# A change to a kernel

A Trainium2 kernel in Tile. Each change is traced through the code before it is run; then its result is given, and at the end why.

## The inputs

From the reference program:

~~~python
D_MODEL = 1024
BATCH = 1
SEQ = 512
DEPTH = 2
POOL_GROUPS = 4
POOL_WINDOWS = (2, 4, 8, 16)
POOL_WIDTH = 3 * D_MODEL // 8
POOL_GROUP_DIM = POOL_WIDTH // POOL_GROUPS
CONV_WIDTH = 3 * D_MODEL // 8
HEAD_DIM = 64
DIL_CONFIGS = ((128, 1), (512, 4), (2048, 16))
HEADS_PER_GROUP = 4
ATTN_HEADS = HEADS_PER_GROUP * len(DIL_CONFIGS)
ATTN_WIDTH = ATTN_HEADS * HEAD_DIM
ATTN_OUT_WIDTH = HEADS_PER_GROUP * HEAD_DIM
ROT_DIM = HEAD_DIM // 4
ROPE_THETA = 500000.0
QUERY_BLOCK = 128
N_BRANCHES = 3
IN_SPLITS = (POOL_WIDTH, CONV_WIDTH, CONV_WIDTH, CONV_WIDTH, ATTN_WIDTH, ATTN_WIDTH, ATTN_WIDTH, N_BRANCHES * D_MODEL)
IN_WIDTH = POOL_WIDTH + 3 * CONV_WIDTH + 3 * ATTN_WIDTH + N_BRANCHES * D_MODEL
MEM_LEN = 256
MEM_HEADS = 4
MEM_HEAD_DIM = D_MODEL // 8
MEM_WIDTH = MEM_HEADS * MEM_HEAD_DIM
D_FF = ((8 * D_MODEL // 3 + 127) // 128) * 128
CONV_K = 3
RMS_EPS = 1e-6
GRID_W = 64
CTX_LEN = 256
ROPE_THETA_2 = 10000.0
ROPE_FREQS = HEAD_DIM // 4
A_HEADS = 8
def setup_inputs(seed=0):
    out = dict(first_inputs(seed))
    for name, value in second_inputs(seed + 1).items():
        if name != "x":
            out[name + "_2"] = value
    return out
def setup_inputs(seed=0):
    import zlib
    import numpy as np
    out = dict(_drawn_inputs(seed))
    spreads = {}
    factors = {'b_mod_2': 2.853,
     'norm_g_2': 4.641,
     'qk_norm_a_2': 8.0,
     'diff_lambda_2': 5.485,
     'diff_subln_2': 8.0,
     'sink_c_2': 8.0,
     'rpb_d_2': 8.0}
    for name, (base, spread) in spreads.items():
        noise = np.random.default_rng([zlib.crc32(name.encode()), seed]).standard_normal(out[name].shape)
        drawn = base * np.exp(spread * noise) if base else spread * noise
        out[name] = __import__('jax').numpy.asarray(drawn.astype(out[name].dtype))
    for name, factor in factors.items():
        out[name] = (out[name] * factor).astype(out[name].dtype)
    return out
~~~

## The kernel

This version passes the check below. Parts that the changes do not touch are left out, as marked.

~~~python
import math
from contextlib import ExitStack
import numpy as np
import concourse.bass as bass
import concourse.tile as tile
from concourse import mybir
from concourse.masks import make_identity
F32 = mybir.dt.float32
F32R = mybir.dt.float32r
BF16 = mybir.dt.bfloat16
I32 = mybir.dt.int32
AF = mybir.ActivationFunctionType
ALU = mybir.AluOpType
AX = mybir.AxisListType.X
PSUM = bass.MemoryType.PSUM
DRAM = bass.MemoryType.DRAM
P = 128
D = 1024
T = 512
NB = T // P
KD = D // P
EPS = 1e-6
NEG = -1e30
POOLW = 384
GATE0 = 4 * 384 + 3 * 768
MEM = 256
# ... lines 27 to 33 stand in the diff
    return ap.rearrange("p (i r) -> p r i", r=NB)
def block_view(ap):
    return ap.rearrange("p (r i) -> p r i", r=NB)
def blk(b):
    return slice(b * P, (b + 1) * P)
def drain(gen):
    for _ in gen:
        pass
class Act(list):
    ready = None
    def at(self, k, b):
        return tuple(z[:, blk(b)] for z in self[k])
    def block(self, b):
        if self.ready is not None:
            self.ready(b)
def chain(*gens):
    for g in gens:
        yield from g
def mix(main, fills, ahead=0.0):
    fills = list(fills)
    b = 0.0
    while b < ahead:
        b += next(fills[0][0], ahead)
    a = b = 0.0
    for c in main:
        a += c
        while fills and b < fills[0][1] * a:
            d = next(fills[0][0], None)
            if d is None:
                fills.pop(0)
# ... lines 64 to 66 left out
class Core:
    def __init__(self, nc, tc, es, I):
        self.nc, self.tc, self.I = nc, tc, I
        pool = lambda name, **kw: es.enter_context(tc.tile_pool(name=name, bufs=1, **kw))
        self.cp = pool("const")
        self.wp = pool("wstream")
        self.ap = pool("acts")
        self.sp = pool("small")
# ... lines 75 to 81 left out
        self.zero = self.cp.tile([P, 1], F32, name="zero")
        nc.vector.memset(self.zero, 0.0)
        self.evac = 0
        self.bg = None
# ... lines 86 to 91 left out
    def pe(self, us):
# ... lines 93 to 97 left out
        if self.bg is not None and self.clk >= self.next_tick and not self.hold_bg:
            self.next_tick = self.clk + CONFIG["tick"] / 10
            with self.tc.high_priority(offset=-CONFIG["bg"]):
                next(self.bg, None)
    def defer(self, us, key, fn):
        self.later.append((self.clk + us, key, fn))
    def need(self, key):
        while True:
            z = next((z for z in self.later if z[1][:len(key)] == key), None)
# ... lines 107 to 111 left out
        a = Act((hl[0][:, k], hl[1][:, k]) for k in range(KD))
        a.ready = lambda b: self.need((hl[2], b))
        return a
    def key(self, name):
        self.n_key += 1
        return f"{name}{self.n_key}"
    def ps1(self, n=512):
        return self.pp.tile([P, n], F32, tag="mm", name="mm", bufs=CONFIG["mm"])
    def ps2(self):
        return self.pp.tile([P, 1024], F32, tag="wide", name="wide", bufs=CONFIG["wide"])
    def t4(self, n=1024, dt=F32):
        return self.ap.tile([P, n], dt, tag="t4", name="t4", bufs=CONFIG["t4"])
    def a4(self, shape, dt=F32):
        return self.ap.tile([P] + list(shape), dt, tag="a4", name="a4", bufs=CONFIG["a4"])
    def pair(self, n=T):
        t = self.a4([2, n], F32R)
        return t[:, 0], t[:, 1]
    def hT(self):
        h = self.ap.tile([P, KD, T], F32R, tag="hTh", name="hTh", bufs=1)
        l = self.ap.tile([P, KD, T], F32R, tag="hTl", name="hTl", bufs=1)
        return h, l, self.key("h")
    def cT(self):
        a = self.ap.tile([P, 2, KD, CTX], F32R, tag="acc", name="acc", bufs=1)
        return a[:, 0], a[:, 1], self.key("c")
    def acc(self, shape):
        return self.ap.tile([P] + list(shape), F32, tag="acc", name="acc", bufs=1)
    def sm(self, n=1):
        return self.sp.tile([P, n], F32, tag=f"sm{n}", name=f"sm{n}", bufs={1: 16, 2: 12}.get(n, 6))
    def dram(self, shape):
        self.n_dram += 1
        return self.dp.tile(shape, F32, name=f"dr{self.n_dram}")
    def row(self, src):
        t = self.a4([src.shape[-1]])
        self.nc.sync.dma_start(out=t, in_=src.to_broadcast([P, src.shape[-1]]))
        return t
    def load(self, src):
        t = self.a4([D])
        self.nc.sync.dma_start(out=t, in_=src)
        return t
    def w(self, *args):
        with self.tc.high_priority(offset=CONFIG["wp"]):
            return self.w_piece(*args)
    def w_piece(self, src, k0, nk, c0, ncol, pairs=False):
        nc = self.nc
        raw = self.wp.tile([P, nk, ncol], F32, tag="wraw", name="wraw", bufs=CONFIG["raw"])
        if pairs and k0 < 4:
            for e in range(2):
                r0 = 256 * e + 64 * k0
                nc.sync.dma_start(out=raw[64 * e:64 * e + 64],
                                  in_=src[r0:r0 + 64 * nk, c0:c0 + ncol].rearrange("(k p) n -> p k n", p=64))
        else:
            nc.sync.dma_start(
                out=raw, in_=src[k0 * P:(k0 + nk) * P, c0:c0 + ncol].rearrange("(k p) n -> p k n", p=P)
            )
        h = self.wp.tile([P, nk, ncol], F32R, tag="wh", name="wh", bufs=CONFIG["w"])
        nc.scalar.copy(h, raw)
        l = self.wp.tile([P, nk, ncol], F32R, tag="wl", name="wl", bufs=CONFIG["w"])
        nc.vector.tensor_sub(l, raw, as32(h))
        return h, l
    def mm3(self, out, L, R, first, last):
        mm = self.nc.tensor.matmul
        mm(out, L[0], R[0], start=first, stop=False)
        mm(out, L[0], R[1], start=False, stop=False)
        mm(out, L[1], R[0], start=False, stop=last)
    def split(self, h, l, src, scale=1.0):
        nc = self.nc
        if scale == 1.0:
            nc.scalar.copy(h, src)
            nc.vector.tensor_sub(l, src, as32(h))
        else:
            nc.scalar.activation(h, src, AF.Copy, scale=scale)
            nc.vector.scalar_tensor_tensor(l, src, scale, as32(h), op0=ALU.mult, op1=ALU.subtract)
    def rstd(self, parts):
        nc = self.nc
        n = parts[0].shape[-1]
        v = self.sm(n)
        if len(parts) == 2:
            nc.vector.tensor_scalar(v, parts[0], parts[1], EPS, op0=ALU.add, op1=ALU.add)
        else:
            nc.vector.tensor_scalar(v, parts[0], EPS, None, op0=ALU.add)
        r = self.sm(n)
        nc.gpsimd.tensor_tensor(r, v, self.mhalf.to_broadcast([P, n]) if n > 1 else self.mhalf, op=ALU.pow)
        return r
    def sq(self, src, n=D):
        ss = self.sm()
        self.nc.scalar.activation(self.junk[:, :src.shape[-1]], src, AF.Square, scale=n ** -0.5, accum_out=ss)
        return ss
    def prenorm(self, x, g, hT, b, d, shift=None):
# ... lines 200 to 203 left out
        for s in cs:
            nc.vector.scalar_tensor_tensor(xs[:, s], x[:, s], r, g[:, s], op0=ALU.mult, op1=ALU.mult)
# ... lines 206 to 208 left out
        def later():
            pt = self.ps2()
            pv = pt.rearrange("p (k t) -> p k t", k=KD)
            for k in range(KD):
                nc.tensor.transpose(pt[:, blk(k)], xs[:, blk(k)], self.ident)
            for i in range(2):
                o = [z[i] if isinstance(z, list) else z[:, 4 * i:4 * i + 4] for z in hT[:2]]
                self.split(o[0][:, :, blk(b)], o[1][:, :, blk(b)], pv[:, 4 * i:4 * i + 4])
        self.defer(CONFIG["d_" + d] / 10, (hT[2], b), later)
# ... lines 218 to 221 left out
    def postnorm(self, x, parts):
        r = self.rstd([p[1] for p in parts])
        for i, (y, _) in enumerate(parts):
            z = x[:, i * 512:(i + 1) * 512]
            self.nc.vector.scalar_tensor_tensor(z, y, r, z, op0=ALU.mult, op1=ALU.add)
    def postnorm2(self, x, ys, g):
        t = self.t4()
        cs = (slice(0, 512), slice(512, 1024))
        self.postnorm(x, [self.gained(y, g[:, s], t[:, s]) for y, s in zip(ys, cs)])
    def fm(self, src, col, act, n=T):
        w = self.w(src, 0, KD, col, P)
        ps = self.ps1(n)
        self.fm_into(ps, w, act, 0, n)
        return ps
    def fm_into(self, ps, w, act, a, b):
        for t in range(a // P, (b + P - 1) // P):
            act.block(t)
        for k in range(KD):
            self.mm3(ps[:, a:b], (w[0][:, k], w[1][:, k]), (act[k][0][:, a:b], act[k][1][:, a:b]), k == 0, k == KD - 1)
            if (k + 1) % CONFIG["sf"] == 0:
                self.pe((b - a) * 3 * CONFIG["sf"] / 2370)
# ... lines 243 to 245 left out
    def halves(self, ws, act):
        pss = [self.ps1() for _ in ws]
        self.hold = True
        for a, b in ((0, 256), (256, 512)):
            for w, ps in zip(ws, pss):
# ... lines 251 to 253 left out
    def tm_into(self, ps, ws, act, b):
# ... lines 255 to 257 left out
        for k in range(nk):
            wh, wl = ws[k // kpp]
            self.mm3(ps, act.at(k, b), (wh[:, k % kpp], wl[:, k % kpp]), k == 0, k == nk - 1)
            if (k + 1) % CONFIG["st"] == 0 or k == nk - 1:
                self.pe(ps.shape[-1] * 3 * (k % CONFIG["st"] + 1) / 2370)
# ... lines 263 to 265 left out
    def tm(self, src, c0, n, acts, evac, between=None, ws=None):
        ws = ws or self.tm_w(src, KD, c0, n)
        for i, (act, blocks, base) in enumerate(acts):
# ... lines 269 to 272 left out
            for b in range(blocks):
                ps = self.ps1(n)
# ... lines 275 to 277 left out
    def softmax2(self, p, S, nmx, den, n):
        nc = self.nc
        v3 = lambda z: z.rearrange("p (b k) -> p b k", b=2)
        nc.vector.tensor_reduce(nmx, v3(S[:, :2 * n]), axis=AX, op=ALU.max, negate=True)
        for i in range(2):
            z = slice(i * n, (i + 1) * n)
            nc.scalar.activation(p[:, z], S[:, z], AF.Exp, bias=nmx[:, i:i + 1], scale=1.0, accum_out=den[:, i:i + 1])
        nc.vector.reciprocal(den, den)
        nc.vector.tensor_mul(v3(p), v3(p), den.rearrange("p (b o) -> p b o", o=1).to_broadcast([P, 2, n]))
    def pair_scores(self, S, segs):
        for c0, n, q, k in segs:
            for i, j in ((0, 0), (0, 1), (1, 0)):
                for e in range(2):
                    z = slice(64 * e, 64 * e + 64)
                    self.nc.tensor.matmul(S[e][:, c0:c0 + n], q[i][z], k[j][z], start=i == 0 and j == 0, stop=i == 1)
    def neg_min(self, out, S, add, acc, start=3e38):
        self.nc.vector.tensor_tensor_reduce(out=out, in0=S, in1=add, scale=-1.0, scalar=start, op0=ALU.add, op1=ALU.min, accum_out=acc)
# ... lines 295 to 299 left out
    def exp2(self, p, nmx, extra=None):
        nc = self.nc
        den = self.sm(2)
# ... lines 303 to 315 left out
    def keys_T(self, ps, n):
        nc = self.nc
        todo = [p[:, blk(m)] for p in ps for m in range(n)]
        out, held = [], []
        for a in range(0, len(todo), 8):
            part = todo[a:a + 8]
            pT = self.t4(len(part) * P)
            held.append(pT)
            for b in range(0, len(part), 4):
                z = part[b:b + 4]
                pt = self.ps1(len(z) * P)
                for i, t in enumerate(z):
                    nc.tensor.transpose(pt[:, blk(i)], t, self.ident)
                o = pT[:, b * P:(b + len(z)) * P]
                if (self.evac >> ((a + b) // 4)) & 1:
                    nc.vector.tensor_copy(o, pt)
                else:
                    nc.scalar.copy(o, pt)
            out += [pT[:, blk(i)] for i in range(len(part))]
        return [out[i * n:(i + 1) * n] for i in range(len(ps))], held
# ... lines 336 to 349 left out
    def pipe(self, units, lag=1, order=0):
# ... lines 351 to 355 left out
        def behind(n):
# ... lines 357 to 359 left out
            if wait and len(wait) >= n:
                _, _, _, t, v = wait.pop(0)
# ... lines 362 to 366 left out
        for u in units:
# ... lines 368 to 378 left out
            wait.append(u)
# ... lines 380 to 397 left out
    ], axis=1)
# ... lines 399 to 415 left out
    for _ in range(n):
# ... lines 417 to 422 left out
def rope1_tables(core, pos, inv):
# ... lines 424 to 435 left out
    parts = iter(range(4))
# ... lines 437 to 448 left out
    for rep in range(2):
# ... lines 450 to 455 left out
        terms = sorted(
            [(c * u, t, c) for t, u in ((hi, 2.0 ** 20), (mid, 2.0 ** 10), (q, 1.0)) for c in C],
            key=lambda z: -z[0],
        )
        for _, t, c in terms:
# ... lines 461 to 470 left out
class Block1:
# ... lines 472 to 474 left out
        nc, I, cp = self.c.nc, self.c.I, self.c.cp
# ... lines 476 to 610 left out
    def attend(self):
# ... lines 612 to 616 left out
        units = []
        po, qs = {}, {}
        order = [(hp, r) for hp in range(2) for r in range(NB)]
        def prep(i):
            if i < len(order):
                hp, r = order[i]
                t = c.t4(768, F32R).rearrange("p (z g t) -> p z g t", z=2, g=3)
                c.split(t[:, 0], t[:, 1], q[r].rearrange("p (g h) t -> p h g t", h=2)[:, hp])
                qs[i] = t
        for i, (hp, r) in enumerate(order):
            st = {}
            def s(i=i, hp=hp, r=r, st=st):
                if i == 0:
                    prep(0)
                t = qs.pop(i)
                S = [c.ps2(), c.ps2()]
                segs = []
                for g in range(3):
                    k = kT[hp][g] if g == 0 else tuple(z[:, blk(r)] for z in kT[hp][g])
                    segs.append(((0, 512, 640)[g], (512, 128, 128)[g], (t[:, 0, g], t[:, 1, g]), k))
                c.pair_scores(S, segs)
                p = [c.t4(768), c.t4(768)]
                mx = c.sm(2)
                for e in range(2):
                    c.neg_min(p[e], S[e][:, :768], self.mask[:, r], mx[:, e:e + 1])
                st["m"] = c.exp2(p, mx)
                st["p"] = p
                prep(i + 1)
            def t(st=st):
                st["pT"], _ = c.keys_T(st["p"], 6)
# ... lines 647 to 677 left out
        c, nc, I = self.c, self.c.nc, self.c.I
# ... lines 679 to 697 left out
        for q, ps in zip(self.mq, c.fm_halves(c.I["w_mq"][l], [j * P for j in range(4)], act)):
            nc.scalar.activation(q, ps, AF.Copy, scale=128 ** -0.5)
    def mem_attend(self, done):
# ... lines 701 to 704 left out
        units = []
        po = {}
        for r in range(NB):
            for j in (0, 2):
                st = {}
                def s(r=r, j=j, st=st):
                    S = c.ps2()
                    p, nmx, den = c.t4(2 * MEM), c.sm(2), c.sm(2)
                    for i in range(2):
                        nc.tensor.matmul(S[:, i * MEM:(i + 1) * MEM], self.mq[j + i][:, blk(r)], kT[:, j + i], start=True, stop=True)
                    c.softmax2(p, S, nmx, den, MEM)
                    st["p"] = p
                def t(st=st):
                    (st["pT"],), _ = c.keys_T([st["p"]], 4)
# ... lines 719 to 756 left out
    def ffn(self, l, act, gpost, finish, early):
# ... lines 758 to 798 left out
        def emit_down(ci):
            ks = chunks[ci]
# ... lines 801 to 832 left out
    def run(self, finish_last, early_last):
        c, nc, I = self.c, self.c.nc, self.c.I
        src = [I["x"].rearrange("(i r) d -> i r d", r=NB)[:, r] for r in range(NB)]
        hT = c.hT()
        with c.tc.high_priority(offset=1000):
# ... lines 838 to 846 left out
        for l in range(2):
# ... lines 848 to 892 left out
            done = []
# ... lines 894 to 924 left out
        self.blocks = blocks
# ... lines 926 to 930 left out
        self.blocks = blocks
# ... lines 932 to 937 left out
CTX = 256
NCB = CTX // P
HALF = slice(0, 64), slice(64, 128)
KEYS = T + CTX
# ... lines 942 to 969 left out
class Mod:
    def __init__(self, core):
        self.c = core
    done = 0
# ... lines 974 to 977 left out
        c, nc, I = self.c, self.c.nc, self.c.I
# ... lines 979 to 983 left out
        self.raw = c.dram([2, 2, 6 * D])
# ... lines 985 to 1031 left out
        ps = c.ps1()
        for i, (acc, _) in enumerate(rows):
# ... lines 1034 to 1036 left out
        for i, (_, dst) in enumerate(rows):
# ... lines 1038 to 1062 left out
class Block2:
    def __init__(self, core, mod):
        self.c, self.m = core, mod
    def consts(self):
        c, nc, I = self.c, self.c.nc, self.c.I
# ... lines 1068 to 1094 left out
        sm = c.sm(2)
        nc.vector.tensor_reduce(sm, pr, axis=AX, op=ALU.add)
        nc.scalar.activation(sm, sm, AF.Exp)
        lam0 = 0.8 - 0.6
        self.nlam = take(1)
# ... lines 1100 to 1120 left out
        nc.scalar.activation(qe(sq), eq, AF.Square, scale=0.125)
# ... lines 1122 to 1126 left out
        nc.vector.tensor_reduce(ss, v3(sq), axis=AX, op=ALU.add)
# ... lines 1128 to 1144 left out
    def to_T(self, t, dsts, scale, key):
# ... lines 1146 to 1157 left out
        c.defer(CONFIG["d_head"] / 10, (key,), later)
    def q_dst(self, dst, b):
        if b < NB:
            return [(0, 2, dst[0][0][:, :, blk(b)]), (2, 4, dst[0][1][:, :, blk(b)])]
        return [(0, 4, dst[1][:, :, blk(b - NB)])]
    def proj_a(self, l, xa, ca, ctx_q):
# ... lines 1164 to 1168 left out
        Q = [c.a4([2, T]) for _ in range(2)], (c.a4([4, CTX]) if ctx_q else None)
        def ev_q(b, ps):
# ... lines 1171 to 1174 left out
            nc.scalar.copy(t.rearrange("p (q e d) -> p e q d", e=2, d=64),
# ... lines 1176 to 1179 left out
        xs, cs = (xa, NB, 0), (ca, NCB, NB)
        yield from c.tm(src, 0, 512, [cs, xs] if ctx_q else [xs], ev_q)
        k = c.a4([KEYS], F32R), c.a4([KEYS], F32R)
        v = c.a4([NB + NCB, P])
        def k_out(b):
            return lambda pv: c.split(k[0][:, blk(b)], k[1][:, blk(b)], pv[:, 0])
        def ev_kv(b, ps):
            nc.scalar.copy(v[:, b], ps[:, 128:256])
# ... lines 1188 to 1191 left out
            nc.scalar.copy(t, ps[:, :128])
# ... lines 1193 to 1195 left out
        yield from c.tm(src, 512, 256, [xs, cs], ev_kv)
        self.A = Q, k, v
    def proj_b(self, xa, ca):
        c, nc = self.c, self.c.nc
        src = c.I["w_in2"][0]
        xs, cs = (xa, NB, 0), (ca, NCB, NB)
        qb = [c.a4([2, T]) for _ in range(2)], c.a4([4, CTX])
        def ev(b, ps, dsts, scale):
            t = c.t4(512)
            nc.scalar.copy(t, ps)
            if b < NB:
                self.rope(t, 8, b)
            self.to_T(t, dsts, scale, "B")
        yield from c.tm(src, 768, 512, [xs, cs], lambda b, ps: ev(b, ps, self.q_dst(qb, b), 0.125))
        kx, kc = [c.a4([2, T]) for _ in range(2)], c.a4([4, CTX])
        yield from c.tm(src, 1280, 512, [xs, cs], lambda b, ps: ev(
            b, ps, [(0, 2, kx[0][:, :, blk(b)]), (2, 4, kx[1][:, :, blk(b)])] if b < NB else [(0, 4, kc[:, :, blk(b - NB)])], 1.0))
        vb = [c.a4([2, 512]) for _ in range(3)]
        yield from c.tm(src, 1792, 512, [xs, cs], lambda b, ps: nc.scalar.copy(vb[b // 2][:, b % 2], ps))
        c.need(("B",))
        K = [c.ap.tile([P, 4, KEYS], F32R, tag=z, name=z, bufs=1) for z in ("hTh", "hTl")]
        for i in range(2):
            c.split(K[0][:, 2 * i:2 * i + 2, :T], K[1][:, 2 * i:2 * i + 2, :T], kx[i])
        c.split(K[0][:, :, T:], K[1][:, :, T:], kc)
        self.B = qb, K, vb
    def proj_d(self, xa, ca):
        c, nc = self.c, self.c.nc
        src = c.I["w_in2"][1]
        vd = [c.a4([2, 512]) for _ in range(3)]
        yield from c.tm(src, 1792, 512, [(xa, NB, 0), (ca, NCB, NB)], lambda b, ps: nc.scalar.copy(vd[b // 2][:, b % 2], ps))
        q2 = [c.a4([2, T]) for _ in range(2)]
        for m in range(4):
            ps = c.fm(src, 768 + m * P, xa)
            nc.scalar.activation(q2[m // 2][:, m % 2], ps, AF.Copy, scale=0.125)
            yield 5.2
        kx = [c.pair() for _ in range(4)]
        kc = [c.a4([4, CTX], F32R) for _ in range(2)]
        kd = [(kx[m], (kc[0][:, m], kc[1][:, m])) for m in range(4)]
        ws = []
        for i, (act, n) in enumerate(((xa, T), (ca, CTX))):
            for m in range(4):
                if i == 0:
                    ws.append(c.w(src, 0, KD, 1280 + m * P, P))
                ps = c.ps1(n)
# ... lines 1240 to 1245 left out
    def ktiles(self, b):
        return list(range(NB + NCB)) if b < NB else list(range(NB, NB + NCB))
    def gqa_units(self, outs, cost, soft, vrange, avail):
# ... lines 1249 to 1251 left out
        units, qs = [], {}
        def prep(kt):
            if kt < 4:
                qs[kt] = c.split_t4([Q[0][kt // 2][:, kt % 2]], T)
        for kt in range(4):
            po = {}
            for b in range(NB):
                st = {}
                def s(kt=kt, b=b, st=st):
                    if kt == 0 and b == 0:
                        prep(0)
                    *st["p"], st["m"] = soft(kt, b, [c.ps2(), c.ps2()], [z[:, blk(b)] for z in qs[kt]], k)
                    if b == 1:
                        prep(kt + 1)
                def t(st=st):
                    p, n = st["p"]
                    st["pT"], st["t"] = c.keys_T(p, n)
                def v(kt=kt, b=b, po=po, st=st):
                    if b == 0:
                        po["t"] = c.ps1()
                    c.pv(po["t"][:, blk(b)], st["pT"], [[va[:, m, HALF[e]] for m in vrange(b)] for e in range(2)])
                    if b == NB - 1:
                        f = outs(kt)
                        c.split(f[0], f[1], po["t"])
                        if kt == 3:
                            avail.append("first")
                units.append((cost, s, lambda st=st: st["m"](), t, v))
        return units
    def attend_a(self, outs, avail):
        c, nc = self.c, self.c.nc
        def soft(kt, b, S, q, k):
            c.pair_scores(S, [(0, T, q, [z[:, :T] for z in k]), (T, CTX, q, [z[:, T:] for z in k])])
            p = [c.t4(KEYS), c.t4(KEYS)]
            return p, KEYS // P, c.exp2(p, c.out_neg(p, S, KEYS))
        return self.gqa_units(outs, 4.0, soft, self.ktiles, avail)
    def attend_actx(self, outs):
        c, nc = self.c, self.c.nc
        Q, k, va = self.A
        units = []
        for kt in range(4):
            st = {}
            def s(kt=kt, st=st):
                q = c.split_t4([Q[1][:, kt]], CTX)
                S = [c.ps2(), c.ps2()]
                c.pair_scores(S, [(i * CTX, CTX, [z[:, blk(i)] for z in q], [z[:, T:] for z in k]) for i in range(NCB)])
                st["p"] = [c.t4(2 * CTX), c.t4(2 * CTX)]
                for e in range(2):
                    c.softmax2(st["p"][e], S[e], c.sm(2), c.sm(2), CTX)
            def t(st=st):
                st["pT"], _ = c.keys_T(st["p"], 4)
            def v(kt=kt, st=st):
                po = c.ps1(CTX)
                vs = [[va[:, NB + m, HALF[e]] for m in range(NCB)] for e in range(2)]
                for i in range(NCB):
                    c.pv(po[:, blk(i)], [z[2 * i:2 * i + 2] for z in st["pT"]], vs)
# ... lines 1307 to 1372 stand in the diff
        def scale():
            nc.vector.tensor_mul(rd, rd, r)
            for h in range(4):
                nc.vector.scalar_tensor_tensor(t[:, blk(h)], po[:, blk(h)], rd[:, h:h + 1], self.subln,
                                               op0=ALU.mult, op1=ALU.mult)
            c.defer(CONFIG["d_sub"] / 10, (key, i), later)
        def later():
            pt = c.ps1()
            for h in range(4):
                nc.tensor.transpose(pt[:, blk(h)], t[:, blk(h)], c.ident)
            c.split(*outs(i), pt.rearrange("p (h t) -> p h t", h=4))
            if done is not None:
                done.append(b)
        c.defer(CONFIG["d_ss"] / 10, (key, i), scale)
    def attend_c(self, outs, avail):
        c, nc = self.c, self.c.nc
        def rng(b):
            return max(b - 1, 0), min(b + 2, NB)
        def soft(kt, b, S, q, k):
            lo, hi = rng(b)
            nl = hi - lo
            n = (nl + 2) * P
            mo = {0: P, NB - 1: 5 * P}.get(b, 0)
            c.pair_scores(S, [(T - nl * P, nl * P, q, [z[:, lo * P:hi * P] for z in k]), (T, CTX, q, [z[:, T:] for z in k])])
            p = [c.t4(n), c.t4(n)]
            mx = c.sm(2)
            sk = [self.nsink[:, kt + 4 * e:kt + 4 * e + 1] for e in range(2)]
            for e in range(2):
                c.neg_min(p[e], S[e][:, T - nl * P:KEYS], self.band[:, mo:mo + n], mx[:, e:e + 1], sk[e])
            return p, nl + 2, c.exp2(p, mx, sk)
        return self.gqa_units(outs, 3.2, soft, lambda b: list(range(*rng(b))) + [NB, NB + 1], avail)
    def load_bias(self):
        c, nc = self.c, self.c.nc
        self.U = []
        for tag in ("hTh", "hTl"):
            u = c.ap.tile([P, 4, 14, 64], F32, tag=tag, name=tag, bufs=1)
            for i in range(4):
                nc.sync.dma_start(out=u[:, i], in_=c.I["rpb"][len(self.U)])
                self.U.append(u[:, i])
    def attend_d(self, outs, done):
        c, nc = self.c, self.c.nc
        qd, kd, vd = self.B
        units, qs = [], {}
        def prep(b):
            if b < NB:
                qs[b] = [z.rearrange("p (k t) -> p k t", k=4) for z in c.split_t4([z[:, :, blk(b)] for z in qd], 4 * P)]
        for b in range(NB):
            po = {}
            for kt in range(4):
                st = {}
                def s(kt=kt, b=b, st=st):
                    if kt == 0 and b == 0:
                        prep(0)
                    S = [c.ps2(), c.ps2()]
                    q = [z[:, kt] for z in qs[b]]
                    c.pair_scores(S, [(0, T, q, kd[kt][0]), (T, CTX, q, kd[kt][1])])
                    p = [c.t4(KEYS), c.t4(KEYS)]
                    m1, mx = c.sm(2), c.sm(2)
                    for e in range(2):
                        c.neg_min(p[e][:, :512], S[e][:, :512],
                                  self.U[2 * kt + e][:, 6 - 2 * b:14 - 2 * b].rearrange("p s k -> p (s k)"), m1[:, e:e + 1])
                        c.neg_min(p[e][:, 512:], S[e][:, 512:768], self.band[:, 3 * P:5 * P], mx[:, e:e + 1], m1[:, e:e + 1])
                    st["m"] = c.exp2(p, mx)
                    st["p"] = p
                    if kt == 2:
                        prep(b + 1)
                def t(st=st):
                    st["pT"], _ = c.keys_T(st["p"], 6)
                def v(kt=kt, b=b, po=po, st=st):
                    if kt == 0:
                        po["t"] = c.ps1()
                    vs = [[vd[m // 2][:, m % 2, (2 * kt + i) * 64:(2 * kt + i) * 64 + 64] for m in range(6)] for i in range(2)]
                    c.pv(po["t"][:, blk(kt)], st["pT"], vs)
                    if kt == 3:
                        pv = po["t"].rearrange("p (k t) -> p k t", k=4)
                        c.split(outs[0][:, :, blk(b)], outs[1][:, :, blk(b)], pv)
                        done.append(b)
                units.append((4.0, s, lambda st=st: st["m"](), t, v))
        return units
    def out_first(self, l, out, y0, s0, avail):
        c, nc = self.c, self.c.nc
        w = c.I["w_out2"][l]
        so = CONFIG["so"]
        while "first" not in avail:
            yield 0.2
        ws = c.tm_w(w, KD, 0, 512, True)
        oX, _ = out()
        def part(ps, act, i, ks):
            for z in ks:
                c.mm3(ps, act.at(z, i), (ws[z // 2][0][:, z % 2], ws[z // 2][1][:, z % 2]), z == ks[0], z == ks[-1])
                if (z + 1) % so == 0:
                    c.pe(so * 0.65)
                    if z < ks[-1]:
                        yield so * 0.65
        for b in range(NB):
            if b % 2 == 0:
                y2 = c.a4([D]) if l else c.t4()
            y0[b] = y2[:, (b % 2) * 512:(b % 2) * 512 + 512]
            ps = c.ps1()
            yield from part(ps, oX, b, range(KD // 2))
            nc.scalar.copy(y0[b], ps)
            yield so * 0.65
        while 0 not in avail:
            yield 0.2
        oT, oC = out()
        order = list(range(NB))
        if oC:
            order[NB - 1:NB - 1] = range(NB, NB + NCB)
        for b in order:
            while min(b, NB) not in avail and NB not in avail:
                yield 0.2
            act, i = (oT, b) if b < NB else (oC, b - NB)
            act.block(i)
            ps = c.ps1()
            if b < NB:
                yield from part(ps, act, i, range(KD // 2, KD))
                nc.vector.tensor_add(y0[b], y0[b], ps)
            else:
                if i == 0:
                    y2 = c.a4([D])
                y0[b] = y2[:, i * 512:i * 512 + 512]
                yield from part(ps, act, i, range(KD))
                nc.scalar.copy(y0[b], ps)
            s0[b] = c.sq(y0[b])
            yield so * 0.65
    def out_proj(self, l, oT, oC, csrc, cdst, y0, s0):
        c, nc = self.c, self.c.nc
        w = c.I["w_out2"][l]
        acts = [(oT, NB, 0)] + ([(oC, NCB, NB)] if oC else [])
        def parts(b, ps, g):
# ... lines 1503 to 1505 left out
        st = {"x": [self.m.row(l, 0, i) for i in (2, 3, 4)]}
        def between():
            st["c"] = [self.m.row(l, 1, i) for i in (2, 3, 4)]
            st["cT"] = [c.a4([KD // 2, CTX], F32R) for _ in range(4)]
            st["key"] = c.key("c")
        def ev(b, ps):
            if b < NB:
                g = st["x"]
                c.postnorm(self.x[b], parts(b, ps, g[0]))
# ... lines 1515 to 1517 left out
            x = c.load(csrc[blk(b - NB)])
            y1 = c.t4(512)
            nc.scalar.copy(y1, ps)
            s1 = c.sq(y1)
            def later():
                nc.vector.tensor_mul(y0[b], y0[b], g[0][:, :512])
                nc.vector.tensor_mul(y1, y1, g[0][:, 512:])
                c.postnorm(x, [(y0[b], s0[b]), (y1, s1)])
                nc.sync.dma_start(out=cdst[blk(b - NB)], in_=x)
                c.prenorm(x, g[1], (t[0:2], t[2:4], st["key"]), b - NB, "opc", shift=g[2])
            c.defer(CONFIG["d_e1"] / 10, (st["key"], b - NB), later)
        up = c.I["w_mlp_in"][l]
        drain(c.tm(w, 512, 512, acts, ev, between, c.tm_w(w, KD, 512, 512, True)))
        t = st.get("cT")
        cact = None
        if t:
            cact = Act((t[k // 4][:, k % 4], t[2 + k // 4][:, k % 4]) for k in range(KD))
            cact.ready = lambda b: c.need((st["key"], b))
        return c.act(hT), cact
    def mlp(self, l, act, cact, finish_x, finish_c):
# ... lines 1538 to 1540 left out
        yc = [c.a4([D]) for _ in range(NCB)] if cact else []
        ys = [yx[:, b] for b in range(NB)] + yc
        CH = 4
        nch = MLP2 // P // CH
        F, FC = {}, {}
        def relu2(ps, n, f):
            r = c.t4(2 * n)
            nc.scalar.activation(r[:, :n], ps, AF.Relu)
            nc.vector.scalar_tensor_tensor(r[:, n:], ps, 0.0, r[:, :n], op0=ALU.max, op1=ALU.mult)
            c.split(f[0], f[1], r[:, n:])
        def emit_c(m, w):
            if not cact:
                return
            ps = c.ps1(CTX)
            c.fm_into(ps, w, cact, 0, CTX)
            if m % 2 == 0:
                FC["t"] = c.a4([2, 2, CTX], F32R)
            f = FC["t"][:, m % 2, 0], FC["t"][:, m % 2, 1]
            relu2(ps, CTX, f)
            F[m] = F[m], f
        def emit_up(m):
# ... lines 1562 to 1569 left out
            elif m >= CH:
                c.hold_bg = m >= MLP2 // P - CH
                w = c.w(up, 0, KD, m * P, P)
                ps = c.ps1()
# ... lines 1574 to 1577 left out
        def one(ch, b, h, ws):
            ps = c.ps1()
            ks = range(ch * CH, ch * CH + CH)
            fs = Act(F[m][b >= NB] if cact else F[m] for m in ks)
            c.tm_into(ps, ws, fs, b if b < NB else b - NB)
            y = ys[b][:, h * 512:(h + 1) * 512]
            if ch == 0:
                nc.scalar.copy(y, ps)
# ... lines 1586 to 1588 left out
        def emit_down(ch):
            get = lambda h: [c.w(down, ch * CH + i, 2, h * 512, 512) for i in range(0, CH, 2)]
            if ch < nch - 1:
                for h in range(2):
                    ws = get(h)
# ... lines 1594 to 1596 left out
            wss = [get(0), get(1)]
# ... lines 1598 to 1610 left out
    def ctx_in(self):
# ... lines 1612 to 1614 left out
        for b in range(NCB):
            c.prenorm(c.load(c.I["ctx"][blk(b)]), ga, cT, b, "ctx", shift=gb)
        return cT
    def run(self, xsrc, hT, cT, out):
        c, nc, I = self.c, self.c.nc, self.c.I
        ctx0, ctx1 = I["ctx"], c.dram([CTX, D])
        xa, ca = c.act(hT), c.act(cT)
        drain(self.proj_a(0, xa, ca, True))
        oA = [None] * 4
        pb = self.proj_b(xa, ca)
        def out_a(kt):
            oA[kt] = c.pair()
            return oA[kt]
        oC, oB, avail, y0, s0 = [], {}, [], {}, {}
        def out_b(i):
            oB[i] = c.a4([2, 4, P], F32R)
            return oB[i][:, 0], oB[i][:, 1]
        def out_in():
            aX, aC = Halves(oA, oB), Act(oC)
            aX.ready = lambda b: c.need(("subx", b))
            aC.ready = lambda b: c.need(("subc", b))
            return aX, aC
        last = self.out_first(0, out_in, y0, s0, avail)
        def units():
            c.evac = CONFIG["eva"]
            yield from self.attend_a(out_a, avail)
            drain(pb)
# ... lines 1642 to 1656 stand in the diff
        self.x = [c.load(s) for s in xsrc]
        act, cact = self.out_proj(0, *out_in(), ctx0, ctx1, y0, s0)
        keep = c.dram([NB, P, D])
        st = {}
        def fin_x():
            self.m.finish(2)
            rows = [self.m.row(0, 0, 5), self.m.row(1, 0, 0), self.m.row(1, 0, 1)]
            st["hT"] = c.hT()
            def f(b, ys):
                c.postnorm2(self.x[b], ys, rows[0])
                c.prenorm(self.x[b], rows[1], st["hT"], b, "mlp", shift=rows[2])
                nc.sync.dma_start(out=keep[b], in_=self.x[b])
            return f
        def fin_c():
            rows = [self.m.row(0, 1, 5), self.m.row(1, 1, 0), self.m.row(1, 1, 1)]
            st["cT"] = c.cT()
            def f(b, ys):
                x = c.load(ctx1[blk(b)])
                def later():
                    c.postnorm2(x, ys, rows[0])
                    c.prenorm(x, rows[1], st["cT"], b, "mlpc", shift=rows[2])
                c.defer(CONFIG["d_e2"] / 10, (st["cT"][2], b), later)
            return f
        self.mlp(0, act, cact, fin_x, fin_c)
# ... lines 1681 to 1687 left out
        oD, avail, y0, s0 = [], [], {}, {}
        def out_in():
            return Act(oC2 + [(oD[0][:, k], oD[1][:, k]) for k in range(4)]), None
        last = self.out_first(1, out_in, y0, s0, avail)
        def units():
            c.evac = CONFIG["evc"]
            yield from self.attend_c(out_c, avail)
            drain(pb)
            c.evac = CONFIG["evd"]
            z = c.ap.tile([P, 2, 4, T], F32R, tag="acc", name="acc", bufs=1)
            oD.extend((z[:, 0], z[:, 1]))
            yield from self.attend_d(oD, avail)
        mix(c.pipe(units(), CONFIG["lagc"], CONFIG["oc"]), [(pb, CONFIG["mixc"] / 100), (last, CONFIG["mixo1"] / 100)], CONFIG["fc"])
        drain(last)
        self.x = [c.load(keep[b]) for b in range(NB)]
        act, _ = self.out_proj(1, *out_in(), None, None, y0, s0)
        def fin_last():
            row = self.m.row(1, 0, 5)
            def f(b, ys):
                c.postnorm2(self.x[b], ys, row)
                for h in range(2):
                    cs = slice(512 * h, 512 * h + 512)
                    nc.sync.dma_start(out=out[blk(b), cs], in_=self.x[b][:, cs])
            return f
        self.mlp(1, act, None, fin_last, None)
def build(nc, tc, I, out):
    with ExitStack() as es:
# ... lines 1715 to 1718 left out
        st = {}
        keep = core.dram([NB, P, D])
        def start():
            b1.consts()
            mod.start()
            core.bg = mod.work()
# ... lines 1725 to 1738 left out
def arrays_of(inp):
# ... lines 1740 to 1750 left out
    tiles = ((0, 0), (1, 0), (0, 1), (1, 1), (2, 1), (1, 2), (2, 2))
    A["pool_w"] = np.stack([bd[:, P * a:P * a + P, P * b:P * b + P] for a, b in tiles], axis=1).transpose(2, 0, 1, 3)
# ... lines 1753 to 1755 left out
    A["c2"] = np.stack([inp["c_2"][0], inp["c_ctx_2"]], axis=-1).reshape(KD, P, 2).transpose(1, 0, 2)
# ... lines 1757 to 1768 left out
def kernel(**inputs):
    import concourse.bacc as bacc
    from concourse.bass_utils import run_bass_kernel_spmd
    arrays = arrays_of({k: np.asarray(v) for k, v in inputs.items()})
    nc = bacc.Bacc("TRN2", target_bir_lowering=False, num_devices=1, dynamic_dma_scratch_size=256)
    I = {
        k: nc.dram_tensor(f"in_{k}", v.shape, mybir.dt.from_np(v.dtype), kind="ExternalInput").ap()
        for k, v in arrays.items()
    }
# ... lines 1778 to 1782 left out
~~~

## The check

Each version is built for the chip and then run in the instruction-level simulator with its race detector on. The run must end, and the outputs must be finite and agree with the reference within bounds. A version can fail by a data race, a semaphore race, a deadlock, NaN or inf, wrong values, a read of memory that it has not written, or a refusal by the build. The simulator fills memory that was never written with NaN and refuses most reads of bytes that still belong to an earlier tile. Tile gives a tile its slot at its first write; tiles of one tag take their slots in the order in which the code first writes them, while other ready work may be reordered; a deadlock over slots is found when the kernel is built.

## Change 1, to the kernel above

~~~diff
--- before.py
+++ after.py
@@ -27,7 +27,7 @@
 DFF = 2816
 NF = DFF // P
 ROT_HALF = 8
-CONFIG = dict(wp=150, s1=16, s2=1, mixo0=45, mixo1=45, so=2, st=2, sf=8, d_e1=60, d_e2=60, d_hn=60, eva=2, evb=2, evc=2, o1=3, om=0, oa=3, oc=3, evd=2, fa=15, fc=10, w1=2, slack=8, sm=4, sr=1, d_ss=25, d_sub=70, mix1=165, mixm=130, laga=2, lagc=2, lag1=1, lagm=1, mixa=115, mixc=140, sz0=[6, 4, 4, 4, 4], sz1=[6, 4, 4, 4, 4], tick=60, bg=1500, d_mem=180, d_wmo=130, d_wout=180, d_in=60, d_ffn=80, d_op=60, d_opc=80, d_mlp=130, d_mlpc=120, d_last=200, d_ctx=100, d_rope=40, d_head=110, d_mod=100, raw=4, w=4, t4=10, a4=18, mm=4, wide=2, ev1=2)
+CONFIG = dict(wp=150, mixo0=45, mixo1=45, so=2, st=2, sf=8, d_e1=60, d_e2=60, d_hn=60, eva=2, evb=2, evc=2, o1=3, om=0, oa=3, oc=3, evd=2, fa=15, fc=10, w1=2, slack=8, d_ss=25, d_sub=70, mix1=165, mixm=130, laga=2, lagc=2, lag1=1, lagm=1, mixa=115, mixc=140, sz0=[6, 4, 4, 4, 4], sz1=[6, 4, 4, 4, 4], tick=60, bg=1500, d_mem=180, d_wmo=130, d_wout=180, d_in=60, d_ffn=80, d_op=60, d_opc=80, d_mlp=130, d_mlpc=120, d_last=200, d_ctx=100, d_rope=40, d_head=110, d_mod=100, raw=4, w=4, t4=10, a4=18, mm=4, wide=2, ev1=2)
 def as32(ap):
     return ap.bitcast(F32)
 def class_view(ap):
@@ -1307,66 +1307,77 @@
                 c.split(outs[kt][0], outs[kt][1], po)
             units.append((2.7, s, None, t, v))
         return units
-    def attend_b(self, outs, blocks, key, done=None):
+    def attend_b(self, outs, outs_c, done):
         c, nc = self.c, self.c.nc
         qb, K, vb = self.B
-        units, qs, rd = [], {}, {}
+        units, qs, den, po = [], {}, {}, {}
         def prep(b):
-            if b in blocks:
+            if b < NB + NCB:
                 src = [z[:, :, blk(b)] for z in qb[0]] if b < NB else [qb[1][:, :, blk(b - NB)]]
                 qs[b] = [z.rearrange("p (h t) -> p h t", h=4) for z in c.split_t4(src, 4 * P)]
-        for b in blocks:
-            po = {}
-            x0, n = (0, KEYS) if b < NB else (T, CTX)
-            for h in range(4):
-                st = {}
-                def s(b=b, h=h, x0=x0, n=n, st=st):
-                    if h == 0 and b == blocks[0]:
-                        prep(b)
-                    S = [c.ps2(), c.ps2()]
-                    q = [z[:, h] for z in qs[b]]
-                    c.pair_scores(S, [(a - x0, w, q, [z[:, h, a:a + w] for z in K])
-                                      for a, w in ((0, T), (T, CTX)) if a >= x0])
-                    den = c.sm(2)
-                    p = [c.t4(n), c.t4(n)]
-                    nmx = c.sm(2)
-                    nc.scalar.copy(p[1], S[1][:, :n])
-                    c.neg_min(p[0], S[0][:, :n], c.zero.to_broadcast([P, n]), nmx[:, 0:1])
-                    nc.vector.tensor_reduce(nmx[:, 1:2], p[1], axis=AX, op=ALU.max, negate=True)
+        def scores(S, b, h, o):
+            if h == 0:
+                if b not in qs:
+                    prep(b)
+                den[b] = c.sm(4), c.sm(4)
+            q = [z[:, h] for z in qs[b]]
+            c.pair_scores(S, [(o + a - (0 if b < NB else T), w, q, [z[:, h, a:a + w] for z in K])
+                              for a, w in ((0, T), (T, CTX)) if b < NB or a >= T])
+            if h == 2 and b != NB - 1:
+                prep(b + 1)
+        def value(b, h, aT):
+            if h == 0:
+                po[b] = c.ps1()
+            ks = self.ktiles(b)
+            for i, m in enumerate(ks):
+                nc.tensor.matmul(po[b][:, blk(h)], aT[i], vb[m // 2][:, m % 2, blk(h)], start=i == 0, stop=i == len(ks) - 1)
+            if h == 3:
+                x = b < NB
+                self.subnorm(po.pop(b), den.pop(b)[0], b, outs if x else outs_c, "subx" if x else "subc",
+                             b if x else b - NB, done if x else None)
+        for i in range(4 * NB):
+            parts = [(i // 4, i % 4, 0, KEYS)] + ([(NB + i // 4, i % 4, KEYS, CTX)] if i < 4 * NCB else [])
+            n = sum(z[3] for z in parts)
+            st = {}
+            def s(parts=parts, n=n, st=st):
+                S = [c.ps2(), c.ps2()]
+                for b, h, o, _ in parts:
+                    scores(S, b, h, o)
+                p = st["p"] = [c.t4(n), c.t4(n)]
+                nc.scalar.copy(p[1], S[1][:, :n])
+                nm = [c.sm(2) for _ in parts]
+                for (b, h, o, w), nmx in zip(parts, nm):
+                    c.neg_min(p[0][:, o:o + w], S[0][:, o:o + w], c.zero.to_broadcast([P, w]), nmx[:, 0:1])
+                for (b, h, o, w), nmx in zip(parts, nm):
+                    nc.vector.tensor_reduce(nmx[:, 1:2], p[1][:, o:o + w], axis=AX, op=ALU.max, negate=True)
+                for (b, h, o, w), nmx in zip(parts, nm):
                     for j in range(2):
-                        nc.scalar.activation(p[j], p[j], AF.Exp, bias=nmx[:, j:j + 1], scale=(-1.0, 1.0)[j], accum_out=den[:, j:j + 1])
-                    st["p"] = p, den
-                    if h == 2:
-                        prep(b + 1)
-                def m(b=b, h=h, st=st):
-                    p, den = st["p"]
-                    if h == 0:
-                        rd[b] = c.sm(4)
-                    r, w = c.sm(2), c.sm()
-                    nc.vector.reciprocal(r, den)
-                    nc.vector.tensor_copy(rd[b][:, h:h + 1], r[:, 0:1])
-                    nc.vector.scalar_tensor_tensor(w, den[:, 0:1], r[:, 1:2], self.nlam, op0=ALU.mult, op1=ALU.mult)
-                    nc.vector.scalar_tensor_tensor(p[0], p[1], w, p[0], op0=ALU.mult, op1=ALU.add)
-                def t(n=n // P, st=st):
-                    (st["aT"],), _ = c.keys_T([st["p"][0][0]], n)
-                def v(b=b, h=h, st=st, po=po):
-                    if h == 0:
-                        po["t"] = c.ps1()
-                    ks = self.ktiles(b)
-                    for i, m in enumerate(ks):
-                        nc.tensor.matmul(po["t"][:, blk(h)], st["aT"][i], vb[m // 2][:, m % 2, blk(h)],
-                                         start=i == 0, stop=i == len(ks) - 1)
-                    if h == 3:
-                        self.subnorm(po["t"], rd.pop(b), b, outs, key, b - blocks[0], done)
-                units.append((3.1 if b < NB else 1.1, s, m, t, v))
+                        nc.scalar.activation(p[j][:, o:o + w], p[j][:, o:o + w], AF.Exp, bias=nmx[:, j:j + 1],
+                                             scale=(-1.0, 1.0)[j], accum_out=den[b][j][:, h:h + 1])
+            def m(parts=parts, st=st):
+                p = st["p"]
+                for b, h, o, n in parts:
+                    w = c.sm()
+                    nc.vector.reciprocal(w, den[b][1][:, h:h + 1])
+                    nc.vector.scalar_tensor_tensor(w, den[b][0][:, h:h + 1], w, self.nlam, op0=ALU.mult, op1=ALU.mult)
+                    nc.vector.scalar_tensor_tensor(p[0][:, o:o + n], p[1][:, o:o + n], w, p[0][:, o:o + n],
+                                                   op0=ALU.mult, op1=ALU.add)
+            def t(n=n // P, st=st):
+                (st["aT"],), _ = c.keys_T([st["p"][0]], n)
+            def v(parts=parts, st=st):
+                for b, h, o, n in parts:
+                    value(b, h, st["aT"][o // P:(o + n) // P])
+            units.append((3.1 if len(parts) == 1 else 4.2, s, m, t, v))
         return units
-    def subnorm(self, po, rd, b, outs, key, i, done):
+    def subnorm(self, po, den, b, outs, key, i, done):
         c, nc = self.c, self.c.nc
         t, sq = c.t4(512), c.t4(512)
         v3 = lambda z: z.rearrange("p (h d) -> p h d", d=P)
         nc.scalar.activation(sq, po, AF.Square, scale=128 ** -0.5)
         ss = c.sm(4)
         nc.vector.tensor_reduce(ss, v3(sq), axis=AX, op=ALU.add)
+        rd = c.sm(4)
+        nc.vector.reciprocal(rd, den)
         nc.vector.tensor_mul(ss, ss, rd)
         nc.vector.tensor_mul(ss, ss, rd)
         r = c.rstd([ss])
@@ -1642,15 +1653,13 @@
             oc = c.ap.tile([P, 2, KD, CTX], F32R, tag="acc", name="acc", bufs=1)
             oC.extend((oc[:, 0, k], oc[:, 1, k]) for k in range(KD))
             c.evac = CONFIG["evb"]
-            side = chain(self.attend_actx(oC), self.attend_b(
-                lambda i: tuple(oc[:, z, 4:, blk(i)] for z in range(2)), [NB, NB + 1], "subc"))
-            for i, u in enumerate(self.attend_b(out_b, list(range(NB)), "subx", avail)):
+            side = iter(self.attend_actx(oC))
+            for i, u in enumerate(self.attend_b(out_b, lambda i: tuple(oc[:, z, 4:, blk(i)] for z in range(2)), avail)):
                 yield u
-                if i < CONFIG["s1"] and i % CONFIG["s2"] == 0 or i >= CONFIG["s1"] and i % CONFIG["sm"] == CONFIG["sr"]:
+                if i >= 4 * NCB - 4:
                     z = next(side, None)
                     if z is not None:
                         yield z
-            yield from side
         mix(c.pipe(units(), CONFIG["laga"], CONFIG["oa"]), [(pb, CONFIG["mixa"] / 100), (last, CONFIG["mixo0"] / 100)], CONFIG["fa"])
         avail.append(NB)
         drain(last)
~~~

### Trace

1. The diff in order.
- `CONFIG` loses `s1`, `s2`, `sm`, `sr`; the pool counts stay (`t4=10`, `mm=4`, `wide=2`).
- `attend_b` now makes 16 units. The first 8 join a token head with a context head: `S` columns 0..767 and 768..1023, `p` tiles of 1024.
- `den` changes from a per-unit `sm(2)` to two `sm(4)` tiles per block, kept until `subnorm`; the per-block `rd` tile built in `m` goes.
- `po` is keyed by block; `value` may open two `ps1` tiles in one unit.
- `subnorm` takes `den`, allocates `rd = c.sm(4)` and takes the reciprocal itself.
- `run` uses `side = iter(self.attend_actx(oC))`, drawn from `i >= 4 * NCB - 4`, with no final `yield from side`.

2. Configuration keys. The printed reads of `s1`, `s2`, `sm` and `sr` are all in the removed lines. `c.sm(...)` is a method, not a key. No printed line reads a missing key.

3. Side units. `attend_actx` returns 4 units, and `i` from 4 to 15 gives 12 draws. All four are taken after i = 4, 5, 6, 7, so dropping the final `yield from side` loses nothing.

4. Score columns. For i = 0, `parts` is (0, 0, 0, 768) and (4, 0, 768, 256). The token part writes 0..511 and 512..767. The context part starts at 768 + 512 - 512 = 768 and ends at 1023. The second and third segments share a PSUM bank, so does the third's `start=True` spoil the second? The Trainium skill says that this flag clears written bits, not data. Each segment's three matmuls for a given `S[e]` are issued before the next segment begins. The second is already complete, so its sums stay.

5. Query preparation. At i = 0, `scores` prepares blocks 0 and 4 because neither is in `qs`. At i = 2, `prep(b + 1)` makes blocks 1 and 5. At i = 6 block 1 prepares 2, while block 5 calls `prep(6)`, which the bound rejects. At i = 14, b = 3 is excluded. Every `qs[b]` is made before it is read.

6. Softmax algebra. `p[0]` holds negated scores with scale -1; `p[1]` holds scores with scale 1. The weight in `m` is `den0 / den1 * nlam`, and the division by `den0` now comes in `subnorm` through `rd`. This equals the old arithmetic. The accumulator outputs go to separate columns `h:h + 1`, and all four are written before `reciprocal(rd, den)`. Each operand read is in SBUF or is the one PSUM tensor input of its VectorE or ScalarE instruction, so no illegal operand appears.

7. Slots of tag `sm4`. `sm` gives `bufs={1: 16, 2: 12}.get(n, 6)`, hence 6. For i = 0..3, blocks 0 and 4 hold four: `den[0][0]`, `den[0][1]`, `den[4][0]`, `den[4][1]`. Two are free. Unit 4 has h = 0 for blocks 1 and 5, so its `s` first-writes four more, in the order `den[1][0]`, `den[1][1]`, `den[5][0]`, `den[5][1]`. Two take the free slots. The others need `den[0][1]` and `den[4][1]`, whose last reader is the reciprocal in unit 3's `m`. That `m` needs only an `sm1` tile, so those slots come free. All 6 are then held by `den[0][0]`, `den[4][0]` and the four new tiles.

8. Is unit 3's `v` written before unit 4's `s`? The body of `pipe` is partly left out. The call passes `CONFIG["laga"]`, which is 2, and the printed lines are `if wait and len(wait) >= n:` with a pop, and `wait.append(u)` once per unit. With a lag of two waiting units, unit 3 is popped when the unit after unit 4 arrives, that is the first actx unit. Popping before or after `s` on that turn makes no difference: unit 4's `s` already stands earlier.

9. Unit 3's `v` calls `subnorm` for block 0. `sq` goes to a `t4` tile, then `ss = c.sm(4)` is first-written by the `tensor_reduce`, and only then does `reciprocal(rd, den)` read `den[0][0]` for the last time. `ss` is the next `sm4` tile in written order, and no slot is free. Which holder can go?
- `den[0][0]` waits for `reciprocal(rd, den)`, whose own output `rd` is an `sm4` tile first-written after `ss`.
- `den[4][0]` waits for `subnorm` of block 4, whose `sm4` tiles come later still.
- `den[1][1]` and `den[5][1]` are read by unit 7's `m`, and `den[1][0]` and `den[5][0]` later yet.
So `ss` can obtain a slot only if the work up to unit 7's `m` can proceed without it.

10. Can other ready work reach unit 7's `m`? Follow PSUM tag `mm` with 4 slots. `po[0]` and `po[4]` are read by `scale`, which needs `r`, hence `ss`; both stay held. Unit 4's `v` has h = 0 for two blocks and opens `po[1]` and `po[5]`. These live until their own `subnorm` after unit 7. All 4 `mm` slots are occupied, and `keys_T` for unit 5 needs `self.ps1(...)`. It stalls, so unit 5's `p[0]` cannot be released by its transposes.

11. Tag `t4` with 10 slots. The stalled `sq` tiles hold 2, once written. `qs[1]` and `qs[5]` hold 4 until unit 7's scores (the body of `split_t4` is left out; its result is used as a high and low part). That leaves 4 for `p` of units 5, 6, 7 and the interleaved actx units, two each, plus `qs[2]` at unit 6. Since `keys_T` of unit 5 onward is blocked, each unit keeps at least `p[0]`. Unit 7's pair cannot be placed. Moreover `t` in `subnorm` is a `t4` tile first-written in `scale`, deferred by `d_ss` = 25/10 µs; `t4` tiles written after it in code must wait for it, and it waits for `r`.

12. The ring is closed. `ss` waits for an `sm4` slot, which waits for unit 7's `m`. That needs unit 7's `p`, which waits for `t4` slots behind `keys_T` and `t`. Those wait for `mm` slots and `r`, and both wait for `ss`. The old code held one `rd` per block and kept `den` in `sm2`, so at most two long-lived `sm4` tiles overlapped `ss`, `v` and `r`.

13. Remaining tags. `sm2` needs two `nm` tiles per joined unit out of 12, less than the old three per plain unit. `sm1` has 16. `wide` still takes two per unit, and `S` is fully read before the next pair. `pT` of 8 tiles is one `t4` tile, since `keys_T` groups by 8. Nothing further is found there.

14. Weighing. Values, bounds and PSUM grouping hold up. The fault found is the six-slot `sm4` tag: six live `den` tiles stand when the first `subnorm` asks for `ss`. The order of first writes fixes it on every schedule, apart from the left-out lines of `pipe`, where a lag of 2 is taken from the printed ones. The forecast is a slot deadlock, expected to be found at build.

Verdict before the run: it deadlocks (chance of passing: 8 in 100).

### Result

The version deadlocked.

~~~text
DeadlockException: Deadlock detected!
Tile wh_19287 (needed by I-19288, InstTensorCopy from kernel.py::167) is waiting for a slot of tag 'wh' (without tag= or offset=, a tile's tag is its name) of pool 'wstream' (bufs=4); all of that tag's slots are held by wh_17948, wh_17955, wh_17961, wh_17967.
Tile wraw_19634 (needed by I-19635, InstDMACopy from kernel.py::163) is waiting for a slot of tag 'wraw' (without tag= or offset=, a tile's tag is its name) of pool 'wstream' (bufs=4); all of that tag's slots are held by wraw_19284, wraw_19291, wraw_19298, wraw_19304.
Tile sm4_18229 (needed by I-18230, InstTensorReduce from kernel.py::1378) is waiting for a slot of tag 'sm4' (without tag= or offset=, a tile's tag is its name) of pool 'small' (bufs=6); all of that tag's slots are held by sm4_17757, sm4_17774, sm4_18088, sm4_18089, sm4_18102, sm4_18103.
Tile mm_18317 (needed by I-18318, InstMatmult from kernel.py::1333) is waiting for a slot of tag 'mm' (without tag= or offset=, a tile's tag is its name) of pool 'ps' (bufs=4); all of that tag's slots are held by mm_17999, mm_18006, mm_18305, mm_18311.
If the tiles on a line above must be live at the same time, raise bufs= for their tag or give some of them another tag.
  line 1788, in kernel: with tile.TileContext(nc) as tc:
~~~

## Trying a fix

Steps 7 and 9 found it: `sm4_18229` is `ss`, and its six holders, `sm4_17757` to `sm4_18103`, are `den` tiles. The repair takes `den` off tag `sm4`; one `c.sm(8)` per block holds both halves, four live at most.

~~~diff
--- before.py
+++ after.py
@@ -1320,5 +1320,6 @@
                 if b not in qs:
                     prep(b)
-                den[b] = c.sm(4), c.sm(4)
+                dn = c.sm(8)
+                den[b] = dn[:, :4], dn[:, 4:]
             q = [z[:, h] for z in qs[b]]
             c.pair_scores(S, [(o + a - (0 if b < NB else T), w, q, [z[:, h, a:a + w] for z in K])
~~~

Tag `sm8` has 6 slots and blocks 0, 4, 1 and 5 need four. `sm4` keeps `ss`, `rd`, `v` and `r`; two back-to-back `subnorm` calls need at most six. If no left-out line already uses `sm8`, the pool grows by 192 bytes per partition, and SBUF looks nearly full. A `t4` or `mm` deadlock may also have been hidden, though the released `scale` should free `po[0]` and `po[4]`. A pass is likely. Chance of passing: 79 in 100.

The patched version passed the check.

The pass confirms that `den` on tag `sm8` lets the first `subnorm` get its `sm4` slots; the patched version was not run on a chip. It cures the fault for the check and gives up no joined unit and no printed part of the change. Whether left-out lines already use `sm8`, or the pool grew, the pass does not show. More slots for `sm4`, in `sm`, would be another place to mend.

## Why change 1 failed

The rule comes from the message and the code: a tag's slots are taken at first write in code order, and a slot whose last reader needs a later tile of the same tag cannot serve the tile before it. For `den[0][0]` that reader is `nc.vector.reciprocal(rd, den)`, behind `ss`; the other five holders are read last by work that stands later still. The old code kept `den` in `sm2`; of the per-block values only `rd[b]` was in `sm4`.

On a chip. The build stops while the instructions are being ordered, so no program exists and nothing reaches a chip.

The trace in hindsight. The forecast was right. Steps 7 and 9 decided it.

Step 10 is false in counting `po[1]` and `po[5]` among the tiles that occupy the 4 `mm` slots: `mm_18317`, likely `po[1]`, is still waiting. Slots `mm_18305` and `mm_18311` are likely the first actx unit's transpose tiles; the spacing of 6 fits one tile, four transposes and one copy in `keys_T`.

Step 11's slot count behind "Unit 7's pair cannot be placed" is unsupported: it rests on the left-out `split_t4`. Its "`qs[1]` and `qs[5]` hold 4" is likely false: between `sm4_17757` and `sm4_17774` the second `den[0]` tile and twelve matmuls leave three ids for `prep(4)`, which fits one `t4` tile and two writes. Step 12's wait for `t4` slots is no better supported (that later `t4` tiles wait their turn behind `t` is a separate point, and would explain why `mm_18305` and `mm_18311` are still held), and its "at most two long-lived `sm4` tiles" is unsupported: the old side units ran block 4 beside blocks of tokens, and `rd` lives until `scale`. Step 8 rested on the left-out body of `pipe`; the ids, unit 4's `den` before `ss`, settle it.

The patched version leaves the order of the units alone and passed, so the `t4` and `mm` pressure of steps 10 and 11 was no second deadlock.

To carry over. When a change moves per-block values into a tag of small tiles or processes two blocks at once, count the tiles of that tag still live at each new first write, including those whose last reader comes after that write.
